# A change to a kernel

A Trainium2 kernel in Tile for eight cores. Each change is traced through the code before it is run; then its result is given, and at the end why.

## The inputs

From the reference program:

~~~python
D_MODEL = 2048
BATCH = 1
SEQ = 512
DEPTH = 1
PLE_DIM = 256
A_HEADS = 16
A_KV_GROUPS = 4
A_REP = A_HEADS // A_KV_GROUPS
HEAD_DIM = 64
A_WIDTH = A_HEADS * HEAD_DIM
A_KV_WIDTH = A_KV_GROUPS * HEAD_DIM
CMP_LEN = 32
CMP_STRIDE = 16
CMP_RATIO = CMP_LEN // CMP_STRIDE
SEL_BLOCK = 64
SEL_TOP_N = 16
WINDOW = 512
Q_BLOCK = 128
FORCE_BONUS = 1000.0
B_WIDTH = D_MODEL // 2
B_GROUPS = 8
B_GROUP_DIM = B_WIDTH // B_GROUPS
B_CHUNK = 128
N_BRANCHES = 2
NEG = -1e30
EPS = 1e-6
IN_SPLITS = [A_WIDTH,
             6 * A_KV_WIDTH,
             3 * A_HEADS,
             A_WIDTH,
             2 * B_WIDTH,
             B_WIDTH,
             N_BRANCHES * D_MODEL]
IN_WIDTH = int(sum(IN_SPLITS))
SPLIT_IDX = [int(c) for c in np.cumsum(IN_SPLITS)[:-1]]
kernel_name = "hybrid_nsa_gmlp_gated_block"
_drawn_inputs = setup_float32
def setup_float32(seed: int = 0) -> dict:
    key = jax.random.key(0)
    ks = jax.random.split(key, 24)
    f32 = jnp.float32
    nrm = lambda k, shape, sc: jax.random.normal(k, shape, f32) * sc
    L = DEPTH
    return {
        "x": nrm(ks[0], (BATCH, SEQ, D_MODEL), 1.0),
        "p": nrm(ks[1], (DEPTH, BATCH, SEQ, PLE_DIM), 1.0),
        "norm_g": 1.0 + nrm(ks[2], (L, D_MODEL), 0.05),
        "w_in": nrm(ks[3], (L, D_MODEL, IN_WIDTH), D_MODEL ** -0.5),
        "cmp_pe_k": nrm(ks[4], (L, CMP_LEN, HEAD_DIM), 0.1),
        "cmp_w1_k": nrm(ks[5], (L, CMP_LEN, HEAD_DIM, HEAD_DIM), (CMP_LEN * HEAD_DIM) ** -0.5),
        "cmp_w2_k": nrm(ks[6], (L, HEAD_DIM, HEAD_DIM), HEAD_DIM ** -0.5),
        "cmp_pe_v": nrm(ks[7], (L, CMP_LEN, HEAD_DIM), 0.1),
        "cmp_w1_v": nrm(ks[8], (L, CMP_LEN, HEAD_DIM, HEAD_DIM), (CMP_LEN * HEAD_DIM) ** -0.5),
        "cmp_w2_v": nrm(ks[9], (L, HEAD_DIM, HEAD_DIM), HEAD_DIM ** -0.5),
        "ln_v_g": 1.0 + nrm(ks[10], (L, B_WIDTH), 0.05),
        "ln_v_b": nrm(ks[11], (L, B_WIDTH), 0.02),
        "sgu_w": nrm(ks[12], (L, B_GROUPS, B_CHUNK, B_CHUNK), B_CHUNK ** -0.5),
        "sgu_b": 1.0 + nrm(ks[13], (L, B_GROUPS, B_CHUNK), 0.05),
        "w_up_a": nrm(ks[14], (L, A_WIDTH, D_MODEL), A_WIDTH ** -0.5),
        "w_up_b": nrm(ks[15], (L, B_WIDTH, D_MODEL), B_WIDTH ** -0.5),
        "w_out": nrm(ks[16], (L, D_MODEL, D_MODEL), D_MODEL ** -0.5),
        "w_ple": nrm(ks[17], (L, PLE_DIM, D_MODEL), PLE_DIM ** -0.5),
        "w_ple_gate": nrm(ks[18], (L, D_MODEL, D_MODEL), D_MODEL ** -0.5),
        "final_g": 1.0 + nrm(ks[19], (D_MODEL,), 0.05),
    }
def setup_float32(seed=0):
    import zlib
    import numpy as np
    out = dict(_drawn_inputs(seed))
    spreads = {}
    factors = {'norm_g': 2.693,
     'cmp_pe_k': 8.0,
     'cmp_w1_k': 4.451,
     'cmp_w2_k': 4.421,
     'cmp_pe_v': 21.044,
     'ln_v_g': 8.0,
     'ln_v_b': 33.621,
     'sgu_b': 6.026}
    for name, (base, spread) in spreads.items():
        noise = np.random.default_rng([zlib.crc32(name.encode()), seed]).standard_normal(out[name].shape)
        drawn = base * np.exp(spread * noise) if base else spread * noise
        out[name] = __import__('jax').numpy.asarray(drawn.astype(out[name].dtype))
    for name, factor in factors.items():
        out[name] = (out[name] * factor).astype(out[name].dtype)
    return out
def setup_inputs():
    return {k: jnp.asarray(v).astype(jnp.bfloat16) for k, v in setup_float32(0).items()}
~~~

## The kernel

This version passes the check below.

~~~python
import numpy as np
from concourse import mybir
import concourse.bass as bass
ALL = ("core_a", "core_b", "hbm")
BF = mybir.dt.bfloat16
F32 = mybir.dt.float32
A = mybir.AluOpType
AF = mybir.ActivationFunctionType
AX = mybir.AxisListType.X
NEG = -1e30
EPS = 1e-6
OQ, OKV, OG, OZA, OUV, OZB, OM = 0, 1024, 2560, 2608, 3632, 5680, 6704
def input_shard_spec():
    return {
        "x": (None, None, ALL),
        "norm_g": (None, ALL),
        "sgu_w": (None, ALL, None, None),
        "sgu_b": (None, ALL, None),
        "ln_v_g": (None, ALL),
        "ln_v_b": (None, ALL),
        "w_up_a": (None, None, ALL),
        "w_up_b": (None, None, ALL),
        "w_out": (None, None, ALL),
        "w_ple": (None, None, ALL),
        "w_ple_gate": (None, None, ALL),
        "final_g": (ALL,),
    }
def kernel(tc, ins, outs):
    nc = tc.nc
    ds = bass.ds
    slopes = np.array([[2.0 ** (-(r + 0.5)), 2.0 ** (-(r + 1.0))] for r in range(8)], dtype=np.float32)
    slope_tab = nc.inline_tensor(slopes, name="slope_tab")
    w_in = ins["w_in"]
    def after(dma, inst):
        tc.add_manual_dep(dma.ins, inst.ins.name, mybir.DependencyInfo(mybir.DependencyClass.Sync, mybir.DependencyReason.DATA))
    with (
        tc.sbuf_pool(name="big", bufs=1) as P,
        tc.sbuf_pool(name="work", bufs=3) as W,
        tc.psum_pool(name="pacc", bufs=3) as PA,
        tc.psum_pool(name="ptr", bufs=2) as PT,
        tc.psum_pool(name="ps", bufs=2) as PS,
        tc.psum_pool(name="pv", bufs=1) as PV,
        tc.manual_schedule(),
    ):
        xown = P.tile([128, 4, 256], BF, name="xown")
        nc.sync.dma_start(out=xown[:], in_=ins["x"][0].rearrange("(i p) f -> p i f", p=128))
        pid = nc.sync.partition_id()
        kap = pid % 2
        kvoff = OKV + 256 * kap + 64 * (pid // 2)
        win3 = lambda off, n: w_in[0, :, ds(off, n)].rearrange("(c p) f -> p c f", p=128)
        gTb = P.tile([128, 2], BF, name="gTb")
        nc.scalar.dma_start(out=gTb[:], in_=ins["norm_g"][0, :].rearrange("(c p) -> p c", p=128))
        sl = P.tile([128, 2], F32, name="sl")
        pid_a = nc.scalar.partition_id()
        nc.scalar.dma_start(out=sl[:], in_=slope_tab[ds(pid_a, 1), :].to_broadcast([128, 2]))
        def wload(name, off, n):
            t = P.tile([128, 16, n], BF, name=name, tag="w4" if n == 128 else "w8", bufs=5 if n == 128 else 2)
            return t, nc.sync.dma_start(out=t[:], in_=win3(off, n))
        wma, _ = wload("wma", OM + 256 * pid, 256)
        ident = P.tile([128, 128], BF, name="ident")
        nc.gpsimd.memset(ident[:], 0.0)
        nc.gpsimd.affine_select(out=ident[:], in_=ident[:], pattern=[[-1, 128]], compare_op=A.not_equal, fill=1.0, base=0, channel_multiplier=1)
        xTp = [P.tile([128, 8, 512], BF, name=f"xT{j}", tag=f"xT{j}") for j in range(2)]
        ssall = P.tile([128, 8, 4], F32, name="ssall")
        kvall = P.tile([128, 8, 512], BF, name="kvall", tag="g8a")
        call = P.tile([64, 8, 32], BF, name="call")
        stall = P.tile([128, 8, 24], F32, name="stall")
        oball = P.tile([128, 8, 512], BF, name="oball", tag="g8b")
        oaall = [P.tile([128, 8, 256], BF, name=f"oaall{h}") for h in range(2)]
        mall = [P.tile([128, 8, 512], BF, name=f"mall{h}") for h in range(2)]
        shared = [*xTp, ssall, kvall, call, stall, oball, *oaall, *mall]
        def gather(dst, src, pat="R p f -> S p R f"):
            cc, slot = cur
            s = next(slot)
            inc = cc.remote_dma_broadcast_einops(dst, src, remote_sem=s, repeat=pat)
            cc.wait_inc(s, inc, acquire=[dst])
        def xT(c):
            return xTp[c % 2][:, c // 2, :]
        CH = [0, 2, 4, 6, 8, 10, 12, 14, 1, 3, 5, 7, 9, 11, 13, 15]
        with tc.collective(replica_groups=[list(range(8))], shared_outs=[t[:] for t in shared], sems=len(shared) + 1) as cc:
            cur = (cc, iter(cc.sems))
            gT = P.tile([128, 2], F32, name="gT")
            nc.vector.tensor_copy(gT[:], gTb[:])
            tx = PT.tile([128, 1024], BF, name="tp")
            for n in range(2):
                for i in range(4):
                    nc.tensor.transpose(tx[:, n * 512 + i * 128:n * 512 + (i + 1) * 128], xown[:, i, n * 128:(n + 1) * 128], ident[:])
            warm = PS.tile([128, 512], F32, name="s")
            for _ in range(36):
                nc.tensor.matmul(warm[:, 0:128], lhsT=ident[:], rhs=ident[:], start=True, stop=True)
            xs = [P.tile([128, 512], BF, name=f"xs{n}") for n in range(2)]
            nc.vector.tensor_scalar(xs[0][:], tx[:, 0:512], gT[:, 0:1], None, A.mult)
            ev1 = nc.scalar.activation(xs[1][:], tx[:, 512:1024], AF.Copy, scale=gT[:, 1:2])
            for hf in range(2):
                gather(xTp[0][:, :, hf * 256:(hf + 1) * 256], xs[0][:, hf * 256:(hf + 1) * 256])
            ssp = P.tile([128, 4], F32, name="ssp")
            jk = W.tile([128, 512], F32, name="jk", tag="f2", bufs=4)
            jk2 = W.tile([128, 512], F32, name="jk2", tag="f2", bufs=4)
            for i in range(2):
                nc.scalar.activation(jk[:, i * 256:(i + 1) * 256], xown[:, i, :], AF.Square, accum_out=ssp[:, i:i + 1])
                nc.vector.tensor_tensor_reduce(jk2[:, i * 256:(i + 1) * 256], xown[:, 2 + i, :], xown[:, 2 + i, :], 1.0, 0.0,
                                               A.mult, A.add, ssp[:, 2 + i:3 + i])
            gather(ssall[:], ssp[:])
            gather(xTp[1][:], xs[1][:])
            wkv = P.tile([128, 16, 240], BF, name="wkv", tag="w8", bufs=2)
            kvsrc = w_in[0, :, ds(kvoff, 1536)].rearrange("(c p) (b f) -> p c b f", p=128, f=512)[:, :, :, 0:64]
            for b, o in ((0, 0), (2, 64), (1, 128)):
                d = nc.sync.dma_start(out=wkv[:, :, o:o + 64], in_=kvsrc[:, :, b, :])
                after(d, ev1)
            nc.sync.dma_start(out=wkv[:, :, 192:240], in_=win3(OG, 48))
            w1 = P.tile([64, 32, 64], BF, name="w1")
            w2 = P.tile([64, 64], BF, name="w2")
            pe = P.tile([32, 64], BF, name="pe")
            def wcmp(k, sx):
                for dst, nm, rr in ((w1, "cmp_w1_", "l d e -> d l e"), (pe, "cmp_pe_", None), (w2, "cmp_w2_", None)):
                    src = ins[nm + sx][0]
                    nc.sync.dma_start(out=dst[:], in_=src.rearrange(rr) if rr else src, cond=(kap == k))
            wcmp(0, "k")
            wq, _ = wload("wq", OQ + 128 * pid, 128)
            wu, _ = wload("wu", OUV + 128 * pid, 128)
            wcmp(1, "v")
            wv, _ = wload("wv", OUV + 1024 + 128 * pid, 128)
            xownT = P.tile([128, 2, 512], BF, name="xownT")
            nc.vector.tensor_copy(xownT[:].rearrange("p n t -> p (n t)"), tx[:])
            pid_v = nc.vector.partition_id()
            ones = P.tile([128, 128], BF, name="ones")
            nc.gpsimd.memset(ones[:], 1.0)
            nhalf = P.tile([128, 4], F32, name="nhalf")
            nc.gpsimd.memset(nhalf[:], -0.5)
            D = W.tile([128, 512], F32, name="D", tag="f2", bufs=4)
            nc.gpsimd.iota(D[:], pattern=[[-1, 512]], base=384, channel_multiplier=1, allow_small_or_imprecise_dtypes=True)
            Dc = P.tile([128, 4, 32], F32, name="Dc")
            nc.gpsimd.iota(Dc[:], pattern=[[128, 4], [-16, 32]], base=-31, channel_multiplier=1, allow_small_or_imprecise_dtypes=True)
            rowv = P.tile([128, 4], F32, name="rowv")
            nc.gpsimd.memset(rowv[:], 1.0)
            nc.gpsimd.affine_select(out=rowv[:], in_=rowv[:], pattern=[[128, 4]], compare_op=A.is_ge, fill=0.0, base=-31, channel_multiplier=1)
            T = P.tile([128, 2, 512], F32, name="T")
            Tc = P.tile([128, 4, 2, 32], F32, name="Tc")
            def bias_tables(h):
                nc.gpsimd.tensor_scalar(T[:, h, :], D[:], sl[:, h:h + 1], None, A.mult)
                nc.gpsimd.affine_select(out=T[:, h, :], in_=T[:, h, :], pattern=[[-1, 512]], compare_op=A.is_ge, fill=-NEG, base=384, channel_multiplier=1)
                nc.gpsimd.tensor_scalar(Tc[:, :, h, :], Dc[:], sl[:, h:h + 1], None, A.mult)
                nc.gpsimd.affine_select(out=Tc[:, :, h, :], in_=Tc[:, :, h, :], pattern=[[128, 4], [-16, 32]], compare_op=A.is_ge, fill=-NEG, base=-31, channel_multiplier=1)
            acca = [PA.tile([128, 512], F32, name="acc") for n in range(2)]
            def mm_ma(cs):
                for t in ((0, 256), (256, 512)) if cs[0] == 0 else ((0, 512),):
                    for n in range(2):
                        for c in cs:
                            nc.tensor.matmul(acca[n][:, t[0]:t[1]], lhsT=wma[:, c, n * 128:(n + 1) * 128], rhs=xT(c)[:, t[0]:t[1]],
                                             start=(c == 0 and t[0] == 0), stop=(c == 15))
            mm_ma(CH[0:8])
            ms = P.tile([128, 4], F32, name="ms")
            nc.vector.reduce_sum(ms[:], ssall[:].rearrange("p r i -> p i r"), AX)
            nc.vector.tensor_scalar(ms[:], ms[:], 1.0 / 2048, EPS, A.mult, A.add)
            r = P.tile([128, 4], F32, name="r")
            nc.gpsimd.tensor_tensor(r[:], ms[:], nhalf[:], A.pow)
            bias_tables(0)
            bias_tables(1)
            rh = P.tile([128, 4], BF, name="rh")
            rhl = P.tile([128, 2, 4], F32, name="rhl")
            nc.vector.tensor_copy(rh[:], r[:])
            nc.vector.tensor_copy(rhl[:, 0, :], rh[:])
            nc.vector.tensor_sub(rhl[:, 1, :], r[:], rhl[:, 0, :])
            dg = W.tile([128, 8, 128], BF, name="dg", tag="f2", bufs=4)
            for a in range(8):
                nc.vector.tensor_scalar(dg[:, a, :], ident[:], rhl[:, a // 4, a % 4:a % 4 + 1], None, A.mult)
            mm_ma(CH[8:16])
            pR = PS.tile([128, 512], F32, name="s")
            dgf = dg[:].rearrange("p a f -> p (a f)")
            for a in range(2):
                nc.tensor.matmul(pR[:], lhsT=ones[:], rhs=dgf[:, a * 512:(a + 1) * 512], start=(a == 0), stop=(a == 1))
            R = P.tile([128, 512], F32, name="R")
            nc.vector.tensor_copy(R[:], pR[:])
            def gate_evac(acc, name):
                z = W.tile([128, 512], F32, name="mz", tag="f2", bufs=4)
                nc.vector.tensor_mul(z[:], acc[:], R[:])
                t = P.tile([128, 512], BF, name=name)
                nc.scalar.activation(t[:], z[:], AF.Tanh, scale=0.5)
                return t
            tma = [gate_evac(acca[n], f"tma{n}") for n in range(2)]
            kvA = PA.tile([128, 512], F32, name="acc")
            kvB = PA.tile([128, 512], F32, name="acc")
            for c in CH:
                nc.tensor.matmul(kvA[:], lhsT=wkv[:, c, 0:128], rhs=xT(c), start=(c == 0), stop=(c == 15))
            for c in CH:
                nc.tensor.matmul(kvB[0:112, :], lhsT=wkv[:, c, 128:240], rhs=xT(c), start=(c == 0), stop=(c == 15))
            kvp = P.tile([128, 512], BF, name="kvp")
            cp = P.tile([64, 32], BF, name="cp")
            cT = W.tile([128, 512], F32, name="cT", tag="f2", bufs=4)
            gl = P.tile([128, 512], BF, name="gl")
            nc.vector.tensor_mul(kvp[64:128, :], kvA[64:128, :], R[64:128, :])
            nc.vector.tensor_mul(cT[0:64, :], kvA[0:64, :], R[0:64, :])
            kvi = nc.vector.tensor_mul(kvp[0:64, :], kvB[0:64, :], R[0:64, :])
            gather(kvall[:], kvp[:])
            nc.vector.tensor_mul(gl[64:112, :], kvB[64:112, :], R[64:112, :])
            wzb, d = wload("wzb", OZB + 128 * pid, 128)
            after(d, kvi)
            lng = P.tile([128, 128], BF, name="lng")
            lnb = P.tile([128, 128], BF, name="lnb")
            nc.sync.dma_start(out=lng[:], in_=ins["ln_v_g"][0:1, :].to_broadcast([128, 128]))
            nc.sync.dma_start(out=lnb[:], in_=ins["ln_v_b"][0:1, :].to_broadcast([128, 128]))
            sgw = P.tile([128, 128], BF, name="sgw")
            nc.sync.dma_start(out=sgw[:], in_=ins["sgu_w"][0, 0])
            sgb = P.tile([1, 4, 128], BF, name="sgb")
            nc.sync.dma_start(out=sgb[:], in_=ins["sgu_b"][0:1, 0:1, :].to_broadcast([1, 4, 128]))
            wza, _ = wload("wza", OZA + 128 * pid, 128)
            def proj(wt, lo, n=128):
                acc = PA.tile([128, 512], F32, name="acc")
                for k, c in enumerate(CH):
                    nc.tensor.matmul(acc[:], lhsT=wt[:, c, lo:lo + n], rhs=xT(c), start=(k == 0), stop=(k == 15))
                    yield
                proj.acc = acc
            def run(g):
                for _ in g:
                    pass
                return proj.acc
            aq = run(proj(wq, 0))
            pp = PT.tile([128, 1024], BF, name="tp")
            nc.tensor.transpose(pp[0:64, 0:32], pe[:], ident[0:32, 0:32])
            for i in range(4):
                nc.tensor.transpose(pp[:, 64 + i * 48:64 + (i + 1) * 48], gl[64:112, i * 128:(i + 1) * 128], ident[64:112, 64:112])
            peT = P.tile([64, 32], F32, name="peT")
            nc.vector.tensor_copy(peT[:], pp[0:64, 0:32])
            gs = P.tile([128, 4, 3, 16], F32, name="gs")
            nc.scalar.activation(gs[:].rearrange("p i b h -> p (i b h)"), pp[:, 64:256], AF.Tanh, scale=0.5)
            qd = P.tile([128, 512], BF, name="qd")
            qc = P.tile([128, 512], BF, name="qc")
            nc.vector.scalar_tensor_tensor(qd[:], aq[:], -0.125, R[:], A.mult, A.mult)
            nc.vector.tensor_copy(qc[0:64, :], qd[64:128, :])
            nc.vector.tensor_copy(qc[64:128, :], qd[0:64, :])
            kc = P.tile([64, 2, 32, 16], BF, name="kc")
            for hh in range(2):
                nc.gpsimd.tensor_tensor(
                    kc[:, hh, :, :], cT[0:64, :].rearrange("p (n l) -> p n l", l=16),
                    peT[:, 16 * hh:16 * hh + 16].unsqueeze(1).to_broadcast([64, 32, 16]), A.add)
            gsel = P.tile([128, 4, 3, 2], F32, name="gsel")
            nc.vector.tensor_scalar(gsel[:], gs[:, :, :, ds(2 * pid_v, 2)], 1.0, None, A.add)
            nc.vector.tensor_tensor(gsel[:, :, 0, :], gsel[:, :, 0, :], rowv[:].unsqueeze(2).to_broadcast([128, 4, 2]), A.mult)
            gu = proj(wu, 0)
            for _ in range(8):
                next(gu)
            ph = PS.tile([128, 512], F32, name="s")
            for l in range(32):
                hh, ll = l // 16, l % 16
                nc.tensor.matmul(ph[0:64, 0:31], lhsT=w1[:, l, :], rhs=kc[:, hh, hh:hh + 31, ll], start=(l == 0), stop=(l == 31))
            hid = P.tile([64, 32], BF, name="hid")
            hth = P.tile([64, 32], F32, name="hth")
            nc.scalar.activation(hth[:, 0:31], ph[0:64, 0:31], AF.Tanh, scale=0.5)
            nc.vector.scalar_tensor_tensor(hid[:, 0:31], hth[:, 0:31], 1.0, ph[0:64, 0:31], A.add, A.mult)
            nc.vector.memset(cp[:], 0.0)
            au = run(gu)
            pc = PS.tile([128, 512], F32, name="s")
            nc.tensor.matmul(pc[0:64, 0:31], lhsT=w2[:], rhs=hid[:, 0:31], start=True, stop=True)
            cpi = nc.vector.tensor_scalar(cp[:, 0:31], pc[0:64, 0:31], 0.5, None, A.mult)
            gather(call[:], cp[:])
            wmb, d = wload("wmb", OM + 2048 + 256 * pid, 256)
            after(d, cpi)
            def wload2(name, c):
                t = P.tile([128, c, 256], BF, name=name + "_sb", **(dict(tag="w4", bufs=5) if c == 8 else {}))
                nc.sync.dma_start(out=t[:], in_=ins[name][0].rearrange("(c p) f -> p c f", p=128))
                return t
            uu = W.tile([128, 512], F32, name="uu", tag="f2", bufs=4)
            nc.vector.tensor_mul(uu[:], au[:], R[:])
            gu = W.tile([128, 512], F32, name="gu", tag="f2", bufs=4)
            nc.scalar.activation(gu[:], uu[:], AF.Gelu_apprx_tanh)
            kx = P.tile([128, 512], BF, name="kx")
            vx = P.tile([128, 512], BF, name="vx")
            cx = P.tile([64, 2, 32], BF, name="cx")
            ksl = (pid_v // 2) * 2
            nc.vector.tensor_copy(vx[:], kvall[:, ds(ksl + 1, 1), :].rearrange("p a f -> p (a f)"))
            nc.vector.tensor_copy(kx[:], kvall[:, ds(ksl, 1), :].rearrange("p a f -> p (a f)"))
            vc = P.tile([32, 64], BF, name="vc")
            pcx = P.tile([128, 8, 32], BF, name="pcx")
            pvn = PA.tile([128, 512], F32, name="acc")
            gv = P.tile([128, 4, 128], F32, name="gv")
            st = P.tile([128, 4, 6], F32, name="st")
            for i in range(4):
                for c in CH:
                    nc.tensor.matmul(pvn[:, i * 128:(i + 1) * 128], lhsT=xT(c)[:, i * 128:(i + 1) * 128], rhs=wv[:, c, :], start=(c == 0), stop=(c == 15))
                if i == 1:
                    ptv = PT.tile([128, 1024], BF, name="tp")
                    for b in range(4):
                        nc.tensor.transpose(ptv[:, b * 128:(b + 1) * 128], vx[:, b * 128:(b + 1) * 128], ident[:])
                    vn = P.tile([128, 4, 128], BF, name="vn")
                    nc.vector.tensor_copy(vn[:].rearrange("p b f -> p (b f)"), ptv[:, 0:512])
                if i == 2:
                    nc.vector.tensor_copy(cx[:], call[:, ds(ksl, 2), :])
                    ptw = PT.tile([128, 1024], BF, name="tp")
                    nc.tensor.transpose(ptw[0:32, 512:576], cx[:, 1, :], ident[0:64, 0:64])
                    nc.scalar.copy(vc[:], ptw[0:32, 512:576])
            psc = PS.tile([128, 512], F32, name="s")
            for qb in range(4):
                for h in range(2):
                    o = (qb * 2 + h) * 32
                    qq = qd if h == 0 else qc
                    nc.tensor.matmul(psc[:, o:o + 32], lhsT=qq[0:64, qb * 128:(qb + 1) * 128], rhs=cx[:, 0, :], start=True, stop=True)
            sc = P.tile([128, 8, 32], F32, name="sc")
            nc.vector.tensor_add(sc[:].rearrange("p a n -> p (a n)"), psc[:, 0:256], Tc[:].rearrange("p a h n -> p (a h n)"))
            mc = P.tile([128, 8], F32, name="mc")
            nc.vector.tensor_reduce(mc[:], sc[:], AX, A.min)
            nc.vector.tensor_tensor(sc[:], sc[:], mc[:].unsqueeze(2).to_broadcast([128, 8, 32]), A.subtract)
            for i in range(4):
                nc.scalar.activation(gv[:, i, :], pvn[:, i * 128:(i + 1) * 128], AF.Gelu_apprx_tanh, scale=r[:, i:i + 1])
                sti = nc.vector.bn_stats(st[:, i, :], gv[:, i, :])
            gather(stall[:], st[:].rearrange("p i s -> p (i s)"))
            nc.scalar.activation(pcx[:], sc[:], AF.Exp, scale=-1.0)
            wog = P.tile([128, 32, 256], BF, name="wog", tag="x16")
            pt = P.tile([128, 4, 256], BF, name="pt")
            d = nc.sync.dma_start(out=pt[:], in_=ins["p"][0, 0].rearrange("(i p) f -> p i f", p=128))
            after(d, sti)
            wple = wload2("w_ple", 2)
            fg = P.tile([128, 256], BF, name="fg")
            nc.sync.dma_start(out=fg[:], in_=ins["final_g"][:].unsqueeze(0).to_broadcast([128, 256]))
            nc.sync.dma_start(out=wog[:, 0:16, :], in_=ins["w_out"][0].rearrange("(c p) f -> p c f", p=128))
            sil = {}
            tmb = []
            def silu2(wt, name):
                yield from proj(wt, 0)
                acc = proj.acc
                z = W.tile([128, 512], F32, name=name + "z", tag="f2", bufs=4)
                nc.vector.tensor_mul(z[:], acc[:], R[:])
                t = W.tile([128, 512], F32, name=name + "t", tag="f2", bufs=4)
                nc.scalar.activation(t[:], z[:], AF.Tanh, scale=0.5)
                o = P.tile([128, 512], BF, name=name + "o")
                nc.vector.scalar_tensor_tensor(o[:], t[:], 1.0, z[:], A.add, A.mult)
                sil[name] = o
            def merge_b(n):
                yield from proj(wmb, n * 128)
                tmb.append(gate_evac(proj.acc, f"tmb{n}"))
            def sgu():
                lmv = P.tile([128, 4, 2], F32, name="lmv")
                stp = P.tile([128, 4, 8, 6], F32, name="stp")
                nc.vector.tensor_copy(stp[:], stall[:].rearrange("p r (i s) -> p i r s", s=6))
                for i in range(4):
                    nc.vector.bn_aggr(lmv[:, i, :], stp[:, i, :, :])
                rs = P.tile([128, 4], F32, name="rs")
                nc.vector.tensor_scalar(rs[:], lmv[:, :, 1], EPS, None, A.add)
                nc.gpsimd.affine_select(out=sgw[:], in_=sgw[:], pattern=[[-1, 128]], compare_op=A.is_ge, fill=0.0, base=0, channel_multiplier=1)
                nc.gpsimd.tensor_tensor(rs[:], rs[:], nhalf[:], A.pow)
                yield
                uz = P.tile([128, 512], BF, name="uz")
                nc.gpsimd.tensor_tensor(uz[:], gu[:], sil["zb"][:], A.mult)
                vh = P.tile([128, 4, 128], F32, name="vh")
                for i in range(4):
                    nc.vector.tensor_scalar(vh[:, i, :], gv[:, i, :], lmv[:, i, 0:1], rs[:, i:i + 1], A.subtract, A.mult)
                vb = P.tile([128, 4, 128], BF, name="vb")
                nc.gpsimd.tensor_tensor(vh[:], vh[:], lng[:].unsqueeze(1).to_broadcast([128, 4, 128]), A.mult)
                nc.gpsimd.tensor_tensor(vb[:], vh[:], lnb[:].unsqueeze(1).to_broadcast([128, 4, 128]), A.add)
                pw = PT.tile([128, 1024], BF, name="tp")
                nc.tensor.transpose(pw[:, 0:128], sgw[:], ident[:])
                wsT = P.tile([128, 128], BF, name="wsT")
                nc.scalar.copy(wsT[:], pw[:, 0:128])
                yield
                psv = PA.tile([128, 512], F32, name="acc")
                nc.tensor.matmul(psv[:], lhsT=ones[0:1, :], rhs=sgb[:].rearrange("p i f -> p (i f)"), start=True, stop=False)
                for i in range(4):
                    nc.tensor.matmul(psv[:, i * 128:(i + 1) * 128], lhsT=vb[:, i, :], rhs=wsT[:], start=False, stop=(i == 3))
                obT = P.tile([128, 512], BF, name="obT")
                nc.vector.scalar_tensor_tensor(obT[:], psv[:], 0.25, uz[:], A.mult, A.mult)
                gather(oball[:], obT[:])
                yield
            def fillers():
                yield from silu2(wzb, "zb")
                yield from silu2(wza, "za")
                for n in range(2):
                    yield from merge_b(n)
            fl = fillers()
            def fill(n):
                for _ in range(n):
                    if next(fl, 1):
                        return
            sg = sgu()
            sbs = {}
            def scores(qb, b):
                nk = (qb + 1) * 128
                for h in range(2):
                    if b == 0 and h == 0:
                        sbs[qb] = (W.tile([128, 4], F32, name="mx"), [])
                    mx, lst = sbs[qb]
                    qq = qd if h == b else qc
                    s = PS.tile([128, 512], F32, name="s")
                    nc.tensor.matmul(s[:, 0:nk], lhsT=qq[64 * b:64 * b + 64, qb * 128:(qb + 1) * 128],
                                     rhs=kx[64 * b:64 * b + 64, 0:nk], start=True, stop=True)
                    sb = W.tile([128, 512], F32, name="sb", bufs=4)
                    a = b * 2 + h
                    nc.vector.tensor_tensor_reduce(sb[:, 0:nk], s[:, 0:nk], T[:, h, (3 - qb) * 128:512], 1.0, 3e38,
                                                   A.add, A.min, mx[:, a:a + 1])
                    lst.append(sb)
            def exps(qb):
                nk = (qb + 1) * 128
                mx, lst = sbs[qb]
                prs = []
                for a in range(4):
                    pr = W.tile([128, 512], BF, name="pr", bufs=4)
                    nc.scalar.activation(pr[:, 0:nk], lst[a][:, 0:nk], AF.Exp, bias=mx[:, a:a + 1], scale=-1.0,
                                         accum_out=sums[:, qb, 1 + a // 2, a % 2:a % 2 + 1])
                    prs.append(pr)
                return prs
            def transp(qb, b, prs):
                tps = PT.tile([128, 1024], BF, name="tp")
                n2 = 2 * (qb + 1) * 128
                for h in range(2):
                    for kb in range(qb + 1):
                        o = (h * (qb + 1) + kb) * 128
                        nc.tensor.transpose(tps[:, o:o + 128], prs[b * 2 + h][:, kb * 128:(kb + 1) * 128], ident[:])
                prT = W.tile([128, 1024], BF, name="prT", bufs=2)
                if b == 0:
                    nc.scalar.copy(prT[:, 0:n2], tps[:, 0:n2])
                else:
                    nc.vector.tensor_copy(prT[:, 0:n2], tps[:, 0:n2])
                return prT
            def pvmm(qb, b, prT, pvp):
                for h in range(2):
                    for kb in range(qb + 1):
                        o = (h * (qb + 1) + kb) * 128
                        nc.tensor.matmul(pvp[:, 1 + b, h, :], lhsT=prT[:, o:o + 128], rhs=vn[:, kb, 64 * b:64 * b + 64],
                                         start=(kb == 0), stop=(kb == qb))
            oaT = P.tile([128, 512], BF, name="oaT")
            def combine(qb, pvp):
                co = W.tile([128, 3, 2], F32, name="co")
                nc.vector.reciprocal(co[:], sums[:, qb, :, :])
                nc.vector.tensor_mul(co[:], co[:], gsel[:, qb, :, :])
                tm = W.tile([128, 3, 2, 64], BF, name="tm")
                nc.vector.tensor_tensor(tm[:].rearrange("p b h f -> p (b h) f"), pvp[:].rearrange("p b h f -> p (b h) f"),
                                        co[:].rearrange("p b h -> p (b h)").unsqueeze(2).to_broadcast([128, 6, 64]), A.mult)
                return tm
            def outp(qb, tm):
                po = PS.tile([128, 512], F32, name="s")
                tmf = tm[:].rearrange("p b h f -> p b (h f)")
                for b in range(3):
                    nc.tensor.matmul(po[:, 0:128], lhsT=tmf[:, b, :], rhs=ident[:], start=(b == 0), stop=(b == 2))
                nc.vector.scalar_tensor_tensor(oaT[:, qb * 128:(qb + 1) * 128], po[:, 0:128], 0.125,
                                               sil["za"][:, qb * 128:(qb + 1) * 128], A.mult, A.mult)
                if qb % 2 == 1:
                    hf = qb // 2
                    gather(oaall[hf][:], oaT[:, hf * 256:(hf + 1) * 256])
            sums = P.tile([128, 4, 3, 2], F32, name="sums")
            pcT = P.tile([32, 8, 128], BF, name="pcT")
            def cmp_attn2():
                nc.vector.reduce_sum(sums[:, :, 0, :], pcx[:].rearrange("p (i h) n -> p i h n", h=2), AX)
                ptc = PT.tile([128, 1024], BF, name="tp")
                for a in range(8):
                    nc.tensor.transpose(ptc[0:32, a * 128:(a + 1) * 128], pcx[:, a, :], ident[:])
                nc.scalar.copy(pcT[:].rearrange("p a n -> p (a n)"), ptc[0:32, :])
            fill(6)
            scores(0, 0)
            fill(4)
            scores(0, 1)
            FL = [(2, 4, 2, 2, 4), (2, 3, 2, 2, 3), (2, 3, 2, 2, 3), (4, 4, 2, 2, 2)]
            prev = None
            for qb in range(4):
                f = FL[qb]
                prs = exps(qb)
                fill(f[0])
                if qb < 3:
                    scores(qb + 1, 0)
                if qb == 0:
                    fill(1)
                    cmp_attn2()
                fill(f[1])
                prT0 = transp(qb, 0, prs)
                if qb < 3:
                    scores(qb + 1, 1)
                if qb in (1, 2):
                    next(sg, None)
                pvp = PV.tile([128, 3, 2, 64], F32, name="pv")
                for h in range(2):
                    nc.tensor.matmul(pvp[:, 0, h, :], lhsT=pcT[:, qb * 2 + h, :], rhs=vc[:], start=True, stop=True)
                fill(f[2])
                prT1 = transp(qb, 1, prs)
                pvmm(qb, 0, prT0, pvp)
                fill(f[3])
                if prev is not None:
                    outp(*prev)
                pvmm(qb, 1, prT1, pvp)
                prev = (qb, combine(qb, pvp))
                if qb == 0:
                    next(sg, None)
                fill(f[4])
            fill(1000)
            outp(*prev)
            wupb = wload2("w_up_b", 8)
            wupa = wload2("w_up_a", 8)
            nc.sync.dma_start(out=wog[:, 16:32, :], in_=ins["w_ple_gate"][0].rearrange("(c p) f -> p c f", p=128))
            mT = [P.tile([128, 2, 256], BF, name=f"mT{h}") for h in range(2)]
            for hf in range(2):
                for n in range(2):
                    acc = PA.tile([128, 2, 256], F32, name="acc")
                    for c in range(8):
                        nc.tensor.matmul(acc[:, 1, :], lhsT=wupb[:, c, n * 128:(n + 1) * 128], rhs=oball[:, c, hf * 256:(hf + 1) * 256], start=(c == 0), stop=(c == 7))
                    for c in range(8):
                        nc.tensor.matmul(acc[:, 0, :], lhsT=wupa[:, c, n * 128:(n + 1) * 128], rhs=oaall[hf][:, c, :], start=(c == 0), stop=(c == 7))
                    m1 = W.tile([128, 256], F32, name="m1", tag="f1", bufs=6)
                    m2 = W.tile([128, 256], F32, name="m2", tag="f1", bufs=6)
                    nc.vector.scalar_tensor_tensor(m1[:], tmb[n][:, hf * 256:(hf + 1) * 256], 1.0, acc[:, 1, :], A.add, A.mult)
                    nc.vector.scalar_tensor_tensor(m2[:], tma[n][:, hf * 256:(hf + 1) * 256], 1.0, acc[:, 0, :], A.add, A.mult)
                    nc.vector.tensor_add(mT[hf][:, n, :], m1[:], m2[:])
                gather(mall[hf][:], mT[hf][:].rearrange("p n t -> p (n t)"))
            pT = P.tile([128, 2, 512], BF, name="pT")
            tpp = PT.tile([128, 1024], BF, name="tp")
            for c in range(2):
                for i in range(4):
                    nc.tensor.transpose(tpp[:, c * 512 + i * 128:c * 512 + (i + 1) * 128], pt[:, i, c * 128:(c + 1) * 128], ident[:])
            nc.scalar.activation(pT[:].rearrange("p c t -> p (c t)"), tpp[:], AF.Copy, scale=0.5)
        x2all = [P.tile([128, 8, 512], BF, name=f"x2all{h}", tag="g8" + "ab"[h]) for h in range(2)]
        fin = [P.tile([128, 2, 8, 256], BF, name=f"fin{j}", tag=f"xT{j}") for j in range(2)]
        finS = P.tile([128, 4, 8, 1], F32, name="finS")
        with tc.collective(replica_groups=[list(range(8))], shared_outs=[x2all[0][:], x2all[1][:], fin[0][:], fin[1][:], finS[:]], sems=10) as cc:
            cur = (cc, iter(cc.sems))
            x2T = [P.tile([128, 2, 256], BF, name=f"x2T{h}") for h in range(2)]
            for hf in range(2):
                ma = mall[hf][:].rearrange("p r (n t) -> p (r n) t", n=2)
                for n in range(2):
                    acc = PA.tile([128, 512], F32, name="acc")
                    for c in range(16):
                        nc.tensor.matmul(acc[:, 0:256], lhsT=wog[:, c, n * 128:(n + 1) * 128], rhs=ma[:, c, :], start=(c == 0), stop=(c == 15))
                    nc.vector.tensor_add(x2T[hf][:, n, :], acc[:, 0:256], xownT[:, n, hf * 256:(hf + 1) * 256])
                gather(x2all[hf][:], x2T[hf][:].rearrange("p n t -> p (n t)"))
            def finish(i):
                last = i == 3
                tot = W.tile([128, 1], F32, name="tot")
                nc.vector.reduce_sum(tot[:], finS[:, i, :, 0], AX)
                nc.vector.tensor_scalar(tot[:], tot[:], 1.0 / 2048, EPS, A.mult, A.add)
                fr = W.tile([128, 1], F32, name="fr")
                nc.gpsimd.tensor_tensor(fr[:], tot[:], nhalf[:, 0:1], A.pow)
                ot = P.tile([128, 8, 256], BF, name="ot", tag="w4", bufs=5)
                orow = outs[0][0, i * 128:(i + 1) * 128, :]
                fi = fin[i // 2][:, i % 2, :, :]
                if last:
                    nc.scalar.activation(ot[:, 0:4, :], fi[:, 0:4, :], AF.Copy, scale=fr[:, 0:1])
                    nc.vector.tensor_scalar(ot[:, 4:8, :], fi[:, 4:8, :], fr[:, 0:1], None, A.mult)
                    nc.sync.dma_start(out=orow[:, 1024:2048], in_=ot[:, 4:8, :].rearrange("p r f -> p (r f)"))
                    nc.scalar.dma_start(out=orow[:, 0:1024], in_=ot[:, 0:4, :].rearrange("p r f -> p (r f)"))
                else:
                    nc.vector.tensor_scalar(ot[:], fi, fr[:, 0:1], None, A.mult)
                    nc.sync.dma_start(out=orow, in_=ot[:].rearrange("p r f -> p (r f)"))
            for i in range(4):
                hf, ii = i // 2, i % 2
                xa = x2all[hf][:].rearrange("p r (n t) -> p (r n) t", n=2)
                acc = PA.tile([128, 2, 256], F32, name="acc")
                for c in range(2):
                    nc.tensor.matmul(acc[:, 1, :], lhsT=pT[:, c, i * 128:(i + 1) * 128], rhs=wple[:, c, :], start=(c == 0), stop=(c == 1))
                px = PT.tile([128, 1024], BF, name="tp")
                for n in range(2):
                    nc.tensor.transpose(px[:, n * 128:(n + 1) * 128], x2T[hf][:, n, ii * 128:(ii + 1) * 128], ident[:])
                for c in range(16):
                    nc.tensor.matmul(acc[:, 0, :], lhsT=xa[:, c, ii * 128:(ii + 1) * 128], rhs=wog[:, 16 + c, :], start=(c == 0), stop=(c == 15))
                tg = W.tile([128, 256], F32, name="tg", tag="f1", bufs=6)
                nc.scalar.activation(tg[:], acc[:, 0, :], AF.Tanh, scale=0.5)
                y = W.tile([128, 256], F32, name="y", tag="f1", bufs=6)
                nc.vector.scalar_tensor_tensor(y[:], tg[:], 1.0, acc[:, 1, :], A.add, A.mult)
                x3 = W.tile([128, 256], F32, name="x3", tag="f1", bufs=6)
                nc.vector.tensor_add(x3[:], y[:], px[:, 0:256])
                fs = P.tile([128, 256], BF, name=f"fs{i}")
                nc.vector.tensor_mul(fs[:], x3[:], fg[:])
                sq = W.tile([128, 256], F32, name="sq", tag="f1", bufs=6)
                ss = P.tile([128, 1], F32, name=f"ss{i}")
                nc.scalar.activation(sq[:], x3[:], AF.Square, accum_out=ss[:])
                gather(fin[i // 2][:, i % 2, :, :], fs[:])
                gather(finS[:, i, :, :], ss[:])
                if i == 2:
                    finish(0)
            for i in range(1, 4):
                finish(i)
~~~

## The check

Each version is built for the chip and then run in the instruction-level simulator with its race detector on. The run must end, and the outputs must be finite and agree with the reference within bounds. A version can fail by a data race, a semaphore race, a deadlock, NaN or inf, wrong values, a read of memory that it has not written, or a refusal by the build. The simulator fills memory that was never written with NaN and refuses most reads of bytes that still belong to an earlier tile. Tile gives a tile its slot at its first write; tiles of one tag take their slots in the order in which the code first writes them, while other ready work may be reordered; a deadlock over slots is found when the kernel is built. The race detector takes semaphore waits and drains, with what follows from them, as order. Queue order serves between TensorE's matmuls and transposes, except in the row-tile case below; on another engine it does not order a compute instruction's write after an earlier compute instruction's read, whatever the distance. It also counts as data races, when nothing orders them, two engines on one PSUM bank and 32-partition quadrant, reads included; two matmuls from different row tiles of one tiling mode into one bank and quadrant; and two Pool instructions in which different Q7 cores both read or both write the same 16 partitions, the cores being counted from each operand's start partition. A wait on an engine's compute instruction covers its earlier compute instructions. Most reads of SBUF or PSUM bytes last written under another tensor's name are refused, padding included.

## Change 1, to the kernel above

~~~diff
--- before.py
+++ after.py
@@ -93,20 +93,20 @@
             ev1 = nc.scalar.activation(xs[1][:], tx[:, 512:1024], AF.Copy, scale=gT[:, 1:2])
             for hf in range(2):
                 gather(xTp[0][:, :, hf * 256:(hf + 1) * 256], xs[0][:, hf * 256:(hf + 1) * 256])
+            gather(xTp[1][:], xs[1][:])
             ssp = P.tile([128, 4], F32, name="ssp")
             jk = W.tile([128, 512], F32, name="jk", tag="f2", bufs=4)
             jk2 = W.tile([128, 512], F32, name="jk2", tag="f2", bufs=4)
             for i in range(2):
                 nc.scalar.activation(jk[:, i * 256:(i + 1) * 256], xown[:, i, :], AF.Square, accum_out=ssp[:, i:i + 1])
-                nc.vector.tensor_tensor_reduce(jk2[:, i * 256:(i + 1) * 256], xown[:, 2 + i, :], xown[:, 2 + i, :], 1.0, 0.0,
+                evs = nc.vector.tensor_tensor_reduce(jk2[:, i * 256:(i + 1) * 256], xown[:, 2 + i, :], xown[:, 2 + i, :], 1.0, 0.0,
                                                A.mult, A.add, ssp[:, 2 + i:3 + i])
             gather(ssall[:], ssp[:])
-            gather(xTp[1][:], xs[1][:])
             wkv = P.tile([128, 16, 240], BF, name="wkv", tag="w8", bufs=2)
             kvsrc = w_in[0, :, ds(kvoff, 1536)].rearrange("(c p) (b f) -> p c b f", p=128, f=512)[:, :, :, 0:64]
             for b, o in ((0, 0), (2, 64), (1, 128)):
                 d = nc.sync.dma_start(out=wkv[:, :, o:o + 64], in_=kvsrc[:, :, b, :])
-                after(d, ev1)
+                after(d, evs)
             nc.sync.dma_start(out=wkv[:, :, 192:240], in_=win3(OG, 48))
             w1 = P.tile([64, 32, 64], BF, name="w1")
             w2 = P.tile([64, 64], BF, name="w2")
@@ -338,8 +338,6 @@
                 nc.gpsimd.affine_select(out=sgw[:], in_=sgw[:], pattern=[[-1, 128]], compare_op=A.is_ge, fill=0.0, base=0, channel_multiplier=1)
                 nc.gpsimd.tensor_tensor(rs[:], rs[:], nhalf[:], A.pow)
                 yield
-                uz = P.tile([128, 512], BF, name="uz")
-                nc.gpsimd.tensor_tensor(uz[:], gu[:], sil["zb"][:], A.mult)
                 vh = P.tile([128, 4, 128], F32, name="vh")
                 for i in range(4):
                     nc.vector.tensor_scalar(vh[:, i, :], gv[:, i, :], lmv[:, i, 0:1], rs[:, i:i + 1], A.subtract, A.mult)
@@ -351,6 +349,8 @@
                 wsT = P.tile([128, 128], BF, name="wsT")
                 nc.scalar.copy(wsT[:], pw[:, 0:128])
                 yield
+                uz = P.tile([128, 512], BF, name="uz")
+                nc.gpsimd.tensor_tensor(uz[:], gu[:], sil["zb"][:], A.mult)
                 psv = PA.tile([128, 512], F32, name="acc")
                 nc.tensor.matmul(psv[:], lhsT=ones[0:1, :], rhs=sgb[:].rearrange("p i f -> p (i f)"), start=True, stop=False)
                 for i in range(4):
@@ -360,8 +360,8 @@
                 gather(oball[:], obT[:])
                 yield
             def fillers():
+                yield from silu2(wza, "za")
                 yield from silu2(wzb, "zb")
-                yield from silu2(wza, "za")
                 for n in range(2):
                     yield from merge_b(n)
             fl = fillers()
@@ -442,43 +442,51 @@
                 for a in range(8):
                     nc.tensor.transpose(ptc[0:32, a * 128:(a + 1) * 128], pcx[:, a, :], ident[:])
                 nc.scalar.copy(pcT[:].rearrange("p a n -> p (a n)"), ptc[0:32, :])
+            FL = (2, 3, 3, 3)
+            prs, prTs, pvps, tms = {}, {}, {}, {}
+            def v0(qb):
+                pvps[qb] = PV.tile([128, 3, 2, 64], F32, name="pv")
+                for h in range(2):
+                    nc.tensor.matmul(pvps[qb][:, 0, h, :], lhsT=pcT[:, qb * 2 + h, :], rhs=vc[:], start=True, stop=True)
+                pvmm(qb, 0, prTs[qb, 0], pvps[qb])
+            def v1(qb):
+                pvmm(qb, 1, prTs[qb, 1], pvps[qb])
+                tms[qb] = combine(qb, pvps[qb])
             fill(6)
             scores(0, 0)
-            fill(4)
+            fill(3)
             scores(0, 1)
-            FL = [(2, 4, 2, 2, 4), (2, 3, 2, 2, 3), (2, 3, 2, 2, 3), (4, 4, 2, 2, 2)]
-            prev = None
+            cmp_attn2()
+            prs[0] = exps(0)
             for qb in range(4):
                 f = FL[qb]
-                prs = exps(qb)
-                fill(f[0])
                 if qb < 3:
+                    fill(f)
                     scores(qb + 1, 0)
-                if qb == 0:
-                    fill(1)
-                    cmp_attn2()
-                fill(f[1])
-                prT0 = transp(qb, 0, prs)
+                if qb == 2:
+                    next(sg, None)
+                fill(f)
+                if qb:
+                    v1(qb - 1)
+                fill(f)
+                prTs[qb, 0] = transp(qb, 0, prs[qb])
                 if qb < 3:
+                    fill(f)
                     scores(qb + 1, 1)
-                if qb in (1, 2):
+                if qb in (0, 1):
                     next(sg, None)
-                pvp = PV.tile([128, 3, 2, 64], F32, name="pv")
-                for h in range(2):
-                    nc.tensor.matmul(pvp[:, 0, h, :], lhsT=pcT[:, qb * 2 + h, :], rhs=vc[:], start=True, stop=True)
-                fill(f[2])
-                prT1 = transp(qb, 1, prs)
-                pvmm(qb, 0, prT0, pvp)
-                fill(f[3])
-                if prev is not None:
-                    outp(*prev)
-                pvmm(qb, 1, prT1, pvp)
-                prev = (qb, combine(qb, pvp))
-                if qb == 0:
-                    next(sg, None)
-                fill(f[4])
+                if qb:
+                    fill(f)
+                    outp(qb - 1, tms[qb - 1])
+                prTs[qb, 1] = transp(qb, 1, prs[qb])
+                if qb < 3:
+                    prs[qb + 1] = exps(qb + 1)
+                fill(f)
+                v0(qb)
+                fill(f)
+            v1(3)
             fill(1000)
-            outp(*prev)
+            outp(3, tms[3])
             wupb = wload2("w_up_b", 8)
             wupa = wload2("w_up_a", 8)
             nc.sync.dma_start(out=wog[:, 16:32, :], in_=ins["w_ple_gate"][0].rearrange("(c p) f -> p c f", p=128))
@@ -520,9 +528,8 @@
                 last = i == 3
                 tot = W.tile([128, 1], F32, name="tot")
                 nc.vector.reduce_sum(tot[:], finS[:, i, :, 0], AX)
-                nc.vector.tensor_scalar(tot[:], tot[:], 1.0 / 2048, EPS, A.mult, A.add)
                 fr = W.tile([128, 1], F32, name="fr")
-                nc.gpsimd.tensor_tensor(fr[:], tot[:], nhalf[:, 0:1], A.pow)
+                nc.gpsimd.tensor_scalar(fr[:], tot[:], 2048 * EPS, -0.5, A.add, A.pow)
                 ot = P.tile([128, 8, 256], BF, name="ot", tag="w4", bufs=5)
                 orow = outs[0][0, i * 128:(i + 1) * 128, :]
                 fi = fin[i // 2][:, i % 2, :, :]
@@ -534,6 +541,8 @@
                 else:
                     nc.vector.tensor_scalar(ot[:], fi, fr[:, 0:1], None, A.mult)
                     nc.sync.dma_start(out=orow, in_=ot[:].rearrange("p r f -> p (r f)"))
+            fgs = P.tile([128, 256], F32, name="fgs")
+            nc.vector.tensor_scalar(fgs[:], fg[:], 2048.0 ** 0.5, None, A.mult)
             for i in range(4):
                 hf, ii = i // 2, i % 2
                 xa = x2all[hf][:].rearrange("p r (n t) -> p (r n) t", n=2)
@@ -552,13 +561,13 @@
                 x3 = W.tile([128, 256], F32, name="x3", tag="f1", bufs=6)
                 nc.vector.tensor_add(x3[:], y[:], px[:, 0:256])
                 fs = P.tile([128, 256], BF, name=f"fs{i}")
-                nc.vector.tensor_mul(fs[:], x3[:], fg[:])
+                nc.vector.tensor_mul(fs[:], x3[:], fgs[:])
                 sq = W.tile([128, 256], F32, name="sq", tag="f1", bufs=6)
                 ss = P.tile([128, 1], F32, name=f"ss{i}")
                 nc.scalar.activation(sq[:], x3[:], AF.Square, accum_out=ss[:])
                 gather(fin[i // 2][:, i % 2, :, :], fs[:])
                 gather(finS[:, i, :, :], ss[:])
-                if i == 2:
+                if i == 1:
                     finish(0)
             for i in range(1, 4):
                 finish(i)
~~~

### Trace

1. Hunks in order.
 - Start: `gather(xTp[1])` moves ahead of `gather(ssall)`, swapping their semaphores; `evs` names the last `tensor_tensor_reduce`, and three `wkv` loads wait on it instead of `ev1`.
 - `sgu`: `uz` (reads `gu`, tag f2, and `sil["zb"]`) moves from stage 2 to stage 3.
 - `fillers`: "za" before "zb".
 - Attention loop: re-pipelined through `v0`, `v1`; touches tags s, tp, pv, acc, sb, pr, prT, mx, co, tm, and `sums`, `pcT`.
 - `finish`: the mean is folded into `gpsimd.tensor_scalar(fr, tot, 2048*EPS, -0.5, add, pow)`; new `fgs`, [128,256] fp32, feeds `fs`.
 - `finish(0)` runs after i == 1.

2. Does the gather swap miscount semaphores? The first collective has 11 shared tiles and `sems=len(shared) + 1` = 12. Gathers: xTp[0] twice, xTp[1], ssall, kvall, call, stall, oball, oaall twice, mall twice: 12. Each takes its own `next(slot)`, and all cores run one program, so each semaphore means the same gather everywhere. `xs[1]` is written by `ev1` before the moved gather.

3. Does replacing `ev1` remove a needed wait? `wkv` is the second w8 tile of `bufs=2`, so its slot is fresh and nothing reads it earlier. `ev1` only delayed the traffic. `evs` is traced above the loads and depends on `xown` alone, so no cycle arises.

4. Are the silu outputs present when traced? A projection yields 16 times; "za" finishes on fill 17, "zb" on 33, merge 0 on 49, merge 1 on 65. Trips: 6+3 = 9. qb 0, f=2: 11, 13, 15, transp, 17, scores(1,1), sgu stage 1, 19, v0(0), 21. qb 1, f=3: 24, 27, v1(0), 30, 33, stage 2, 36, outp(0), 39, v0(1), 42. qb 2: 45, stage 3, then 48, 51, 54, 57, outp(1), 60, 63. qb 3 reaches 65, the end. `outp(0)` at 36 finds "za" from 17; `uz` after 45 finds "zb" from 33. Three `next(sg)` calls run all three stages, so `gather(oball...)` is issued before the merges.

5. Tag f2, four slots. After `gu` come zaz, zat, zbz, zbt. `uz`, the last reader of `gu`, is now traced after zbt and needs `sil["zb"]`, which needs zbt. Could zbt be forced onto `gu`'s slot, closing a circle? At zbt the live tiles are `gu` and zbz. zaz and zat had their last read in the za `scalar_tensor_tensor`, at fill 17, and `uu` was read by the Gelu. With slots drawn from those that are free, two are available. A strict rotation by four would give `gu`'s slot and a cycle; allocation is from a free pool, so zbt need not wait for `gu`. The mz tile of merge 0 comes at fill 49, after `uz`. This is the narrowest place so far.

6. sb and pr, four slots each. `exps(0)` is issued before `scores(1, 0)`, and `exps(qb+1)` ahead of `scores(qb+2, 0)`, so the four sb tiles are read before being retaken. `exps(qb+1)` follows both transposes of qb, the last readers of `prs[qb]`. mx has three slots and at most two live tiles.

7. prT, two slots. (0,0) is read in v0(0), at the end of trip 0; (1,0) is written in trip 1 afterwards. (0,1) is read in `v1(0)`, traced ahead of `transp(1, 0)`. Middle trip 2: v1(1) comes before transp(2,0), and v0(1) closed trip 1. Last: v1(3) runs after the loop with both tiles kept.

8. pv, one slot. `v0(qb)` allocates it after `v1(qb - 1)`, whose `combine` is the last reader. The tile is 3*2*64*4 = 1536 bytes, one bank. By the Trainium skill's PSUM page, `first_mm` clears the bits of the whole bank over the quadrants written. Does splitting v0 from v1 cut a group open? The compressed products are single matmuls; `pvmm` finishes kb = 0..qb for one h before the next start. Fills between v0 and v1 write acc banks. No partial sum in this bank is open when a start comes.

9. s and tp, two slots each: every tile is evacuated right after its matmuls or transposes (the score reduction, `outp`, the prT copy, pcT, wsT). acc, three slots: one filler projection and `psv`, whose obT copy follows immediately. No long holder remains.

10. `cmp_attn2` now stands before `exps(0)`. It reads `pcx`, written by the earlier Exp, and writes `sums[:, :, 0, :]` and `pcT` before v0(0). `exps(qb)` writes `sums[:, qb, 1:3]`, different bytes. `combine(qb)` in v1(qb) thus reads six written values, exps(qb) being a trip earlier. tm and co have three slots and about one live tile. `outp(1)` and `outp(3)` gather the halves of oaT after both column blocks are written.

11. `finish` numerics: (tot + 2048*EPS)^-0.5 * 2048^0.5 = (tot/2048 + EPS)^-0.5; the root is carried by `fgs` into `fs`. `ss` is still taken from unscaled `x3`, so it is not scaled twice. The bf16 rounding of `fs` is relative, hence comparable.

12. Is the Pool operand legal? `tot` and `fr` are SBUF [128,1] fp32, no PSUM. Pool already runs `tensor_scalar` here, and `A.pow` through `tensor_tensor`; the Trainium skill does not say whether pow may be a second scalar op on Pool, a small residue. `fr` crosses from Pool to ScalarE and VectorE as a tracked tile.

13. Space, with `fgs` (+1024 bytes). Large shared and weight tiles: xT 16384, g8a/g8b 16384, oaall 8192, mall 16384, w4 20480, w8 16384, wog 16384 = 110592. Remaining P tiles, `fgs` included: 65216. W: f2 8192, sb 8192, pr 4096, prT 4096, tm 2304, f1 6144, small 384 = 33408. Total 209216 against about 208 KiB: about 3,600 bytes remain.

14. `finish(0)` at i == 1 reads `fin[0][:, 0]` and `finS[:, 0]`, gathered at i = 0 by every core before it waits. No core withholds an i = 0 send on another's finish, so no circle of cores. The second collective still makes 2+8 = 10 gathers for `sems=10`. ot has five w4 slots; the weights there are read already. `fgs` is written from the loaded `fg` before the loop, under its own name.

15. Stage 3 on Pool: `uz` follows `vb`, touches disjoint bytes, and starts at partition 0 over all 128, so each Q7 core keeps its own 16 partitions. `obT` on VectorE waits on `uz` as a tracked read.

16. Weighing: no certain fault was found. The riskiest new access is `uz` reading `gu` after zbt; it closes because za's `scalar_tensor_tensor` released zaz and zat earlier. Lesser risks are the pow form on Pool and the margin of about 3,600 bytes. The expectation is that the version builds, ends and agrees with the reference.

Verdict before the run: it passes the check (chance of passing: 80 in 100).

### Result

The version was refused by the build.

~~~text
AssertionError: tensor_scalar on nc.gpsimd: op0=add and op1=pow must each be one of bypass, add, subtract, mult, max, min, is_equal, is_gt, is_ge, is_le, is_lt, the Pool engine's TENSOR_SCALAR op set (neuron-cc: NCC_IXCG966 "Instruction engine check failed (Pool)"; a bit-vector op pair is a Vector-engine-only form there, NCC_IBIR766). not_equal and the bit-vector ops run on nc.vector.tensor_scalar; divide, pow, mod and abs_max on neither engine's tensor_scalar
~~~

## Trying a fix

The message refuses `tensor_scalar` on `nc.gpsimd` because op1=pow is outside the Pool op set; its op0=add is in the set. The one such call is in `finish`: `nc.gpsimd.tensor_scalar(fr[:], tot[:], 2048 * EPS, -0.5, A.add, A.pow)`, which the change put in place of a `tensor_tensor` pow against `nhalf`. Step 12 left just this form open as a small residue. The message rules pow out of VectorE's `tensor_scalar` too, so moving the call there is no cure. A repair must keep the sum `tot + 2048 * EPS`, because `fgs` carries the root of 2048, and raise it by an accepted form. Pool can take the add alone, then `tensor_tensor` with `nhalf`, as `r` and `rs` do. Keeping both on Pool leaves VectorE without the step that the change removed. The other printed Pool `tensor_scalar` calls use mult alone.

~~~diff
--- before.py
+++ after.py
@@ -530,5 +530,6 @@
                 nc.vector.reduce_sum(tot[:], finS[:, i, :, 0], AX)
                 fr = W.tile([128, 1], F32, name="fr")
-                nc.gpsimd.tensor_scalar(fr[:], tot[:], 2048 * EPS, -0.5, A.add, A.pow)
+                nc.gpsimd.tensor_scalar(tot[:], tot[:], 2048 * EPS, None, A.add)
+                nc.gpsimd.tensor_tensor(fr[:], tot[:], nhalf[:, 0:1], A.pow)
                 ot = P.tile([128, 8, 256], BF, name="ot", tag="w4", bufs=5)
                 orow = outs[0][0, i * 128:(i + 1) * 128, :]
~~~

Both forms already build elsewhere in the kernel, and the value of `fr` is unchanged. No tile is added: `tot` is rewritten in place, element for element, and both Pool operations start at partition 0, so each Q7 core keeps its partitions. The refusal may have hidden a later one: the f2 slots around `gu` and zbt, or the margin of about 3,600 bytes in step 13. Both recount as sound, so a pass is likely. Chance of passing: 85 in 100.

The patched version passed the check.

The run confirms that the refused form was the fault and that no second one lay behind it; the patched version was not run on a chip. The patch cures the fault for the check, adds one Pool instruction in each `finish`, and gives up only the fold of add and pow into one instruction. "Both forms already build elsewhere" goes too far: no other printed Pool `tensor_scalar` adds, and `ms` and `rs` get their EPS on VectorE.

## Why change 1 failed

The deciding rule comes from the message: each op of a Pool `tensor_scalar` must belong to that instruction's own set, whatever other Pool instructions accept. Pow is not in the set.

Before the change no `tensor_scalar` had to raise a power. VectorE scaled the sum and added EPS, and `nc.gpsimd.tensor_tensor(fr[:], tot[:], nhalf[:, 0:1], A.pow)` read the exponent -0.5 from a memset tile.

On a chip. The build refuses this version, so no program exists and nothing reaches a chip.

The trace in hindsight. Step 12 reached the right line and let it go: "Pool already runs `tensor_scalar` here, and `A.pow` through `tensor_tensor`". Legality was put together from two different instructions. Every Pool `tensor_scalar` in the first kernel, in `bias_tables`, uses only `A.mult`, and every pow there is a `tensor_tensor` against `nhalf`. So no printed line ran pow in a `tensor_scalar`. The tile `nhalf`, kept only to hold -0.5, was a sign that an immediate exponent had been avoided, though not proof. The step called the gap "a small residue", and step 16 ranked it below `uz`.

The fills ending at 65 and the 12 and 10 gathers hold on recount. Step 11's algebra is right, and the patched version keeps `fgs`. Step 10 understates one distance: `exps(qb)` is issued two trips before `v1(qb)`, not one, and its conclusion stands. Step 4 ends too broadly: the matmuls of merge 0 are traced from fill 33 on, so `gather(oball...)`, after fill 45, comes before the evacuation of merge 0 but not before the merges; nothing turns on it. The risks of steps 5 and 13, the first of which step 16 ranked highest, were not met: the patched version has the same f2 order and adds no tile, and it passed.

To carry over. When a change gives an instruction an ALU op that no working line shows in it, as by folding two instructions into one, check each ALU op against the op set of that exact instruction on that engine; an op accepted in Pool `tensor_tensor` is no evidence for Pool `tensor_scalar`.
